# A change to a kernel

A Trainium2 kernel in raw Bass. Each change is traced through the code before it is run; then its result is given, and at the end why.

## The inputs

From the reference program:

~~~python
D_MODEL = 1024
BATCH = 1
SEQ = 512
DEPTH = 2
MLA_HEADS = 8
MLA_Q_LORA = 256
MLA_KV_LORA = 128
MLA_NOPE = 64
MLA_ROPE = 32
MLA_V = 64
DIFF_HEADS = 8
DIFF_HEAD_DIM = 32
DIFF_ROT = DIFF_HEAD_DIM // 4
DIFF_QK = DIFF_HEADS * 2 * DIFF_HEAD_DIM
DIFF_V = DIFF_HEADS * 2 * DIFF_HEAD_DIM
SSM_GROUP = 16
SSM_GROUPS = 32
SSM_WIDTH = SSM_GROUP * SSM_GROUPS
SSM_STATE = 64
N_BRANCH = 3
IN_WIDTH = MLA_Q_LORA + MLA_KV_LORA + MLA_ROPE + 2 * DIFF_QK + DIFF_V + SSM_WIDTH + N_BRANCH * D_MODEL
ROPE_THETA = 500000.0
Q_BLOCK = 128
N_EXPERTS = 32
N_GROUPS = 8
EXPERTS_PER_GROUP = N_EXPERTS // N_GROUPS
TOP_K = 2
EXPERT_FF = 512
MOE_BLOCK = 128
DN_ALPHA = (2 * DEPTH) ** 0.25
DN_BETA = (8 * DEPTH) ** -0.25
LN_EPS = 1e-5
RMS_EPS = 1e-6
kernel_name = "hybrid_mla_diff_s5_moe_deepnorm"
~~~

The reference program's inputs, by name, type and shape:

~~~text
x: float32 [1, 512, 1024]
positions: int32 [1, 512]
w_in: float32 [2, 1024, 5536]
b_gate: float32 [2, 3, 1024]
mla_q_norm: float32 [2, 256]
mla_w_uq: float32 [2, 256, 768]
mla_kv_norm: float32 [2, 128]
mla_w_ukv: float32 [2, 128, 1024]
mla_w_out: float32 [2, 512, 1024]
diff_lambda: float32 [2, 4, 32]
diff_subln: float32 [2, 64]
diff_w_out: float32 [2, 512, 1024]
ssm_a_re: float32 [2, 32, 64]
ssm_a_im: float32 [2, 32, 64]
ssm_log_dt: float32 [2, 32]
ssm_b_re: float32 [2, 32, 64, 16]
ssm_b_im: float32 [2, 32, 64, 16]
ssm_c_re: float32 [2, 32, 16, 64]
ssm_c_im: float32 [2, 32, 16, 64]
ssm_d: float32 [2, 512]
ssm_w_glu: float32 [2, 512, 2048]
w_o: float32 [2, 1024, 1024]
ln_gain: float32 [2, 2, 1024]
ln_bias: float32 [2, 2, 1024]
router_w: float32 [1024, 32]
router_bias: float32 [32]
moe_w_gate: float32 [2, 32, 1024, 512]
moe_w_up: float32 [2, 32, 1024, 512]
moe_w_down: float32 [2, 32, 512, 1024]
~~~

## The kernel

This version passes the check below. Parts that the changes do not touch are left out, as marked.

~~~python
import math
from contextlib import ExitStack
import numpy as np
import concourse.bass as bass
from concourse import mybir
F32 = mybir.dt.float32
I32 = mybir.dt.int32
U32 = mybir.dt.uint32
ALU = mybir.AluOpType
ACT = mybir.ActivationFunctionType
AXX = mybir.AxisListType.X
P = 128
BANK = 512
DEPTH = 2
SEQ = 512
D_MODEL = 1024
TT = SEQ // P
KD = D_MODEL // P
Q_LORA, KV_LORA, ROPE_A, NOPE, V_DIM = 256, 128, 32, 64, 64
HEADS = 8
# ... lines 21 to 25 left out
OFF_SSM = OFF_DIFF + 3 * DIFF_COLS
SSM_W, GROUP, GROUPS, STATES = 512, 16, 32, 64
OFF_GATE = OFF_SSM + SSM_W
STILES = GROUPS * STATES // P
FINE = 32
COARSE = SEQ // FINE
DOUBLINGS = 10
EXPERTS, EGROUPS, EPER, FF = 32, 8, 4, 512
# ... lines 34 to 39 stand in the diff
THETA = 500000.0
NEG = -1e30
# ... lines 42 to 77 left out
def layer_table():
    li = np.array([0.8 - 0.6 * math.exp(-0.3 * l) for l in range(DEPTH)])
# ... lines 80 to 87 stand in the diff
    q_ready=(0, 2, 0, 0, 0, 0), kv_ready=(0, 2, 0, 0, 0, 0), diff_copied=(0, 2, 0, 0, 0, 0),
    diff_ready=(0, 2, 0, 0, 0, 0), max_ready=(0, 6, 0, 0, 0, 0), mix_ready=(0, 8, 0, 0, 0, 0),
    oa_ready=(0, 2, 0, 0, 0, 0), pads_ready=(0, 1, 0, 0, 0, 0), rot_ready=(0, 4, 0, 0, 0, 0),
    scan_ready=(0, 4, 0, 0, 0, 0), h_ready=(0, 4, 0, 0, 0, 0),
# ... lines 92 to 97 stand in the diff
for _b in range(7):
    RAISED[f"full{_b}"] = RAISED[f"b{_b}"]
    RAISED[f"free{_b}"] = RAISED[f"b{_b}"]
RAISED["free7"] = RAISED["b7"]
def at(name, phase, n, step=0):
    v = n
    for k, (ph, steps) in enumerate(STEPS.items()):
# ... lines 105 to 110 stand in the diff
    def reset(self):
        self.eng.sem_clear(self.sem)
        self.n = 0
    def add(self, ins):
        ins.then_inc(self.sem, 1)
        self.n += 1
        return ins
    def wait(self):
        if self.n:
            self.eng.wait_ge(self.sem, self.n)
    def then(self, ins):
        self.add(ins)
        self.wait()
def build(nc, t_in, consts, layer_consts, out):
    ctx = ExitStack()
    sb = ctx.enter_context(nc.sbuf_tensor("sb", [P, 53100], F32))
    psum = ctx.enter_context(nc.psum_tensor("psum", [P, 8, BANK], F32))
    pos_i = ctx.enter_context(nc.sbuf_tensor("pos_i", [P, TT], I32))
    row_x = [ctx.enter_context(nc.sbuf_tensor(f"row_x{i}", [P, 1], U32)) for i in range(2)]
    row_y = [ctx.enter_context(nc.sbuf_tensor(f"row_y{i}", [P, 1], U32)) for i in range(2)]
    row_none = ctx.enter_context(nc.sbuf_tensor("row_none", [P, 1], U32))
# ... lines 132 to 137 stand in the diff
            self.at, self.end = start, end
        def take(self, *dims):
            n = int(np.prod(dims))
            v = sb[:, self.at:self.at + n]
            self.at += n
            assert self.at <= self.end, (self.at, self.end)
            if len(dims) > 1:
                names = "abcd"[:len(dims)]
                spec = " ".join(names)
                v = v.rearrange(f"p ({spec}) -> p {spec}", **dict(zip(names, dims)))
            return v
# ... lines 149 to 152 left out
    ident, ones = const("ident"), const("ones")
    xT = kept.take(KD, SEQ)
    uT = kept.take(4, SEQ)
    yT = kept.take(4, SEQ)
    x_at = kept.at
# ... lines 158 to 170 left out
    a1 = Area(base, 53100)
    wd = a1.take(2, KD, 3 * P)
# ... lines 173 to 178 stand in the diff
    radius, phi = a1.take(STILES), a1.take(STILES)
    bbar = a1.take(2, STILES, GROUP)
    c_nat = a1.take(2, 4, STATES)
# ... lines 182 to 198 left out
    a3 = Area(heads_at, 53100)
    q_h, k_h, v_h = a3.take(TT, 96), a3.take(TT, 96), a3.take(TT, 64)
# ... lines 201 to 207 stand in the diff
    soft = a3.take(12, TT)
    pads = Area(x_at + 2048, x_at + 4096).take(4, 512)
    bT, cT = a3.take(2, 512), a3.take(2, 4, 32)
# ... lines 211 to 228 stand in the diff
    a6 = Area(base, 53100)
    e_down = [a6.take(KF, D_MODEL) for _ in range(2)]
    xg = [a6.take(D_MODEL) for _ in range(2)]
# ... lines 232 to 252 left out
    def sem(name):
        sems[name] = ctx.enter_context(nc.semaphore(name))
        return sems[name]
    setup_in = sem("setup_in")
    setup_ang = sem("setup_ang")
    setup_trig = sem("setup_trig")
    setup_zero = sem("setup_zero")
    layer_first = sem("layer_first").num
    full = [sem(f"full{b}") for b in range(8)]
    free = [sem(f"free{b}") for b in range(8)]
    L = {n: sem(n) for n in RAISED if n[0:4] not in ("full", "free") and not (n[0] == "b" and n[1:].isdigit())}
# ... lines 264 to 272 stand in the diff
    score_ready, pick_ready, slots_ready, xmid_ready = (sem(n) for n in ("score_ready", "pick_ready", "slots_ready", "xmid_ready"))
    layer_last = sem("layer_last").num
    pass_first = sem("pass_first").num
    STAGES = ("idx", "x0", "x1", "gate", "up", "h", "y0", "y1")
    efull = {b: sem(f"efull_{b}") for b in STAGES}
    efree = {b: sem(f"efree_{b}") for b in STAGES}
    ebank = {b: k for k, b in enumerate(STAGES)}
    sel_ready, he_ready, silu_ready, rows_ready = sem("sel_ready"), sem("he_ready"), sem("silu_ready"), sem("rows_ready")
    eg_in, eu_in, ed_in = ([sem(f"{n}_in{i}") for i in range(2)] for n in ("eg", "eu", "ed"))
    pass_last = sem("pass_last").num
    gathered = [sem(f"gathered{i}") for i in range(2)]
    scattered = [sem(f"scattered{i}") for i in range(2)]
    arr = {n: sem(f"arrive_{n}") for n in ("layer", "moe", "pass", "passed", "end")}
    go = {n: sem(f"go_{n}") for n in ("layer", "moe", "pass", "passed", "end")}
    tick = sem("tick")
    chains = {n: sem(f"chain_{n}") for n in ("pe", "act", "dve", "pool")}
    out_done = sem("out_done")
# ... lines 290 to 293 left out
    def host(sp, name, clears, start=True):
# ... lines 295 to 300 left out
    def claim(pe, b, phase, u, step=0):
        v = at(f"free{b}", phase, u, step)
        if not (isinstance(v, int) and v == 0):
            pe.wait_ge(free[b], v)
    def filled(eng, b, phase, u, step=0):
        eng.wait_ge(full[b], at(f"full{b}", phase, u + 1, step))
# ... lines 307 to 312 stand in the diff
    S3 = lambda v, *shape: v.to_broadcast(list(shape))
    ctx.enter_context(nc.allow_non_contiguous_dma(reason="small parameters, a number for each partition"))
    block = ctx.enter_context(nc.Block())
    @block.sync
    def _(sp):
        sp.dma_start(cst, consts).then_inc(setup_in, 16)
        sp.dma_start(x_tok, tok3(x_d[0])).then_inc(setup_in, 16)
        sp.dma_start(pos_i[:], t_in["positions"].rearrange("a (t p) -> p (a t)", p=P)).then_inc(setup_in, 16)
        sp.dma_start(router_w, rows(t_in["router_w"])).then_inc(setup_in, 16)
        sp.dma_start(router_b, bcast(t_in["router_bias"])).then_inc(setup_in, 16)
        sp.wait_ge(setup_in, 80)
        with sp.Fori(0, DEPTH) as l:
            host(sp, "layer", [range(layer_first, layer_last + 1), go["moe"], go["end"]])
            wl = w_in[l]
# ... lines 327 to 342 left out
            sp.dma_start(w_ssm, rows(wl[:, OFF_SSM:OFF_SSM + SSM_W])).then_inc(wssm_in, 16)
            for dst, src in loads:
                sp.dma_start(dst, src).then_inc(small_in, 16)
            sp.dma_start(w_mla, rows(wl[:, 0:MLA_COLS])).then_inc(wmla_in, 16)
            sp.dma_start(uq, rows(t_in["mla_w_uq"][l])).then_inc(wuq_in, 16)
# ... lines 348 to 384 stand in the diff
            filled(sp, 5, "merge", 1, 1)
            sp.wait_ge(L["merged_ready"], at("merged_ready", "merge", 12, 1))
            sp.dma_start(ln_g, bcast(t_in["ln_gain"][l][0])).then_inc(ln_in, 16)
            sp.dma_start(ln_b, bcast(t_in["ln_bias"][l][0])).then_inc(ln_in, 16)
            sp.dma_start(ln2_g, bcast(t_in["ln_gain"][l][1])).then_inc(ln2_in, 16)
            sp.dma_start(ln2_b, bcast(t_in["ln_bias"][l][1])).then_inc(ln2_in, 16)
            def expert_loads(w, names, q):
                for i in range(2):
                    sp.dma_start(w[i], rows(t_in[names[0]][l][2 * q + i])).then_inc(names[1][i], 16)
# ... lines 394 to 399 left out
            sp.dma_start(tok3(x_mid), x_tok).then_inc(xmid_ready, 16)
# ... lines 401 to 403 left out
            with sp.Fori(0, PASSES) as ps:
                with sp.If(most_chosen > ps * SLOTS):
# ... lines 406 to 409 left out
                    with sp.Fori(1, PAIRS) as q:
                        sp.wait_ge(efull["gate"], q)
# ... lines 412 to 429 left out
    def _(pe):
        ch = Chain(pe, chains["pe"])
        pe.wait_ge(setup_in, 80)
        with pe.Fori(0, DEPTH) as l:
# ... lines 434 to 442 left out
            for c in range(4):
# ... lines 444 to 448 left out
                mm.then_inc(full[c], 1)
            pe.wait_ge(wmla_in, 16)
            for t in range(TT):
                for k in range(KD):
                    mm = pe.matmul(psum[:, 4 + t, 0:MLA_COLS], xT[:, k, t * P:(t + 1) * P], w_mla[:, k, :], start=(k == 0), stop=(k == KD - 1))
                mm.then_inc(full[4 + t], 1)
            pe.wait_ge(L["lora_ready"], 1)
            for j in range(3):
# ... lines 457 to 459 left out
                mm.then_inc(full[j], 1)
# ... lines 461 to 463 left out
            with pe.Fori(0, 4) as c:
                par_w = c % 2
                pe.wait_ge(L["pads_ready"], at("pads_ready", "heads", 1, c))
                for i in range(4):
                    claim(pe, 6, "heads", i, c)
                    for j in range(4):
                        mm = pe.transpose(psum[:, 6, j * P:(j + 1) * P], pads[:, i, j * P:(j + 1) * P], ident)
# ... lines 471 to 477 stand in the diff
                            mm = pe.matmul(psum[:, 4, t * 96:(t + 1) * 96], loraT[:, k, t * P:(t + 1) * P],
                                           uq[:, k, bass.ds(h * 96, 96)], start=(k == 0), stop=(k == 1))
                    mm.then_inc(full[4], 1)
# ... lines 481 to 484 left out
                    mm.then_inc(full[5], 1)
                    if hh == 0:
                        pe.wait_ge(L["wd_ready"], at("wd_ready", "heads", 1, c))
                    for i, b in enumerate((6, 4)):
# ... lines 489 to 494 left out
                        mm.then_inc(full[b], 1)
                    pe.wait_ge(L["q_ready"], at("q_ready", "heads", hh + 1, c))
# ... lines 497 to 499 left out
                    mm.then_inc(full[5], 1)
                    pe.wait_ge(L["kv_ready"], at("kv_ready", "heads", hh + 1, c))
# ... lines 502 to 504 left out
                    mm.then_inc(full[6], 1)
                    def scores(q, k, u):
                        for t in range(TT):
# ... lines 508 to 527 stand in the diff
                    emptied(pe, 6, "heads", u6 + 1, c)
                    scores(qT[0:96, :], kT[0:96, :], 0)
                    pe.wait_ge(L["diff_ready"], at("diff_ready", "heads", hh + 1, c))
                    for i, b, u in ((0, 4, u4 + 2), (1, 5, u5 + 2)):
# ... lines 532 to 535 left out
                        mm.then_inc(full[b], 1)
                    for j in range(2):
                        for i in range(2):
                            claim(pe, 6, "heads", u6 + 2 + 2 * j + i, c)
                            if hh == 0 and j == 0 and i == 0:
                                emptied(pe, 6, "heads", 3, c)
# ... lines 542 to 552 stand in the diff
                        pe.wait_ge(L["h_ready"], at("h_ready", "heads", tile + 1, c))
                        if tile == 0:
                            claim(pe, 7, "heads", 0, c)
                        for i in range(2):
                            mm = pe.matmul(psum[32 * tile:32 * tile + 32, 7, :], cT[:, i, tile, :], hst[:, tile % 2, i, :],
# ... lines 558 to 568 stand in the diff
            for i in range(4):
                claim(pe, i, "join", 0)
                for t in range(TT):
                    pe.wait_ge(L["ob_ready"], at("ob_ready", "join", t + 1))
                    mm = pe.transpose(psum[:, i, t * P:(t + 1) * P], ob_tok[:, t, 2 * i:2 * i + 2, :].rearrange("p a b -> p (a b)"), ident)
# ... lines 574 to 595 stand in the diff
                            for k in range(4):
                                mm = pe.matmul(psum[:, 4 + b, :], src[:, k, tok], wy[3][:, k, :], start=(k == 0), stop=(k == 3))
                            mm.then_inc(full[4 + b], 1)
# ... lines 599 to 601 left out
                        mm.then_inc(full[2 + b], 1)
            for k in range(KD):
                claim(pe, k, "tail", 0)
                for t in range(TT):
                    pe.wait_ge(L["merged_ready"], at("merged_ready", "merge", 9 + t, 1))
                    mm = pe.transpose(psum[:, k, t * P:(t + 1) * P], merged[:, t, k * P:(k + 1) * P], ident)
                mm.then_inc(full[k], 1)
            for k in range(KD):
                emptied(pe, k, "tail", 0)
            pe.wait_ge(wo_in, 16)
            for t in range(TT):
                for n in range(2):
# ... lines 614 to 616 left out
                    mm.then_inc(full[b], 1)
            for k in range(KD):
# ... lines 619 to 622 left out
                mm.then_inc(full[k], 1)
# ... lines 624 to 637 left out
            with pe.Fori(0, PASSES) as ps:
                with pe.If(most_chosen > ps * SLOTS):
# ... lines 640 to 656 left out
                    def product(stage, lhs, chunks, w, cols):
                        for k in range(chunks):
                            for i in range(2):
                                half = slice(i * SLOTS, (i + 1) * SLOTS)
# ... lines 661 to 694 left out
    def _(act):
        ch = Chain(act, chains["act"])
        copy = lambda o, i: act.copy(o, i)
# ... lines 698 to 700 left out
        with act.Fori(0, DEPTH) as l:
# ... lines 702 to 729 left out
            for j in range(3):
                filled(act, j, "front", 2)
                copy(loraT[:, j, :], psum[:, j, :]).then_inc(free[j], 1)
            with act.Fori(0, 4) as c:
                ch.reset()
                for i in range(2):
                    filled(act, 6, "heads", i, c)
                    copy(bT[:, i, :], psum[:, 6, :]).then_inc(free[6], 1)
                for i in range(2):
                    filled(act, 6, "heads", 2 + i, c)
                    for j in range(4):
                        ins = copy(cT[:, i, j, :], psum[:, 6, j * 160:j * 160 + 32])
                        if j < 3:
# ... lines 743 to 749 stand in the diff
                        act.wait_ge(krope_ready, 1)
                    ch.add(copy(k_h[:, :, 0:NOPE], kv[:, :, 0:NOPE]))
                    ch.add(copy(k_h[:, :, NOPE:96], krope))
                    copy(v_h, kv[:, :, NOPE:P]).then_inc(free[5], 1)
                    act.drain().then_inc(L["kv_ready"], 1)
                    for i, b in enumerate((6, 4)):
                        filled(act, b, "heads", (u6, u4 + 1)[i], c)
                        copy(d_h[:, 2 * i:2 * i + 2, :], psum[:, b, 0:384].rearrange("p (t n) -> p t n", t=2)).then_inc(free[b], 1)
                    act.drain().then_inc(L["diff_copied"], 1)
                    filled(act, 5, "heads", u5 + 1, c)
                    copy(qT[0:96, :], psum[0:96, 5, :]).then_inc(free[5], 1)
                    filled(act, 4, "heads", u4 + 2, c)
                    copy(dqT[0:64, :], psum[0:64, 4, :]).then_inc(free[4], 1)
                    def take_bu(j):
                        tile = 2 * hh + j
                        for i in range(2):
                            filled(act, 6, "heads", u6 + 2 + 2 * j + i, c)
                            copy(bu[:, tile % 2, i, :], psum[:, 6, :]).then_inc(free[6], 1)
# ... lines 768 to 789 stand in the diff
            act.wait_ge(L["rms_mean"], at("rms_mean", "join", 1))
            act.activation(ms_b, ms_b, ACT.Sqrt).then_inc(L["rms_root"], 1)
# ... lines 792 to 809 stand in the diff
                    act.activation(st[:, t, 14:15], st[:, t, 13:14], ACT.Sqrt).then_inc(L["ln_root"], 1)
            for k in range(0, KD, 2):
                filled(act, k, "tail", 0)
                copy(xT[:, k, :], psum[:, k, :]).then_inc(free[k], 1)
            roots(ln_st, "tail")
            for k in range(0, KD, 2):
                filled(act, k, "tail", 2)
                copy(xT[:, k, :], psum[:, k, :]).then_inc(free[k], 1)
            filled(act, 0, "tail", 3)
            act.activation(sc, psum[:, 0, 0:TT * EXPERTS].rearrange("p (t e) -> p t e", t=TT), ACT.Sigmoid).then_inc(free[0], 1)
            meet(act, "moe")
            most_chosen = act.value_load(most[0:1, 0:1], min_val=0, max_val=SEQ)
            with act.Fori(0, PASSES) as ps:
                with act.If(most_chosen > ps * SLOTS):
                    meet(act, "pass")
                    def take_x(q):
                        act.wait_ge(efull["x0"], q + 1)
                        copy(xgT[:, 0:4, :].rearrange("p a b -> p (a b)"), psum[:, ebank["x0"], :]).then_inc(efree["x0"], 1)
                    take_x(0)
                    with act.Fori(0, PAIRS // 2) as two:
                        for par in range(2):
                            q = two * 2 + par
                            act.wait_ge(efull["gate"], q + 1)
                            act.wait_ge(efree["up"], q + 1)
                            act.activation(silu, psum[:, ebank["gate"], :], ACT.Silu).then_inc(efree["gate"], 1)
                            take_x(q + 1)
                            act.wait_ge(efull["h"], q + 1)
                            copy(hT.rearrange("p a b -> p (a b)"), psum[:, ebank["h"], :]).then_inc(efree["h"], 1)
# ... lines 838 to 845 left out
    def _(v):
        ch = Chain(v, chains["dve"])
        tt, ts, stt = v.tensor_tensor, v.tensor_scalar, v.scalar_tensor_tensor
# ... lines 849 to 853 left out
        ch.then(stt(out=rope_ang[:, 0], in0=rope_ang[:, 1], scalar=-PI_HI, in1=rope_ang[:, 0], op0=ALU.mult, op1=ALU.add))
        ch.then(stt(out=rope_ang[:, 0], in0=rope_ang[:, 1], scalar=-PI_LO, in1=rope_ang[:, 0], op0=ALU.mult, op1=ALU.add))
# ... lines 856 to 866 left out
        with v.Fori(0, DEPTH) as l:
# ... lines 868 to 898 left out
            ch.add(tt(krope[:, :, 0:16], rtmp[:, 0, :, 0:16], rtmp[:, 1, :, 16:32], ALU.subtract))
            ch.then(tt(krope[:, :, 16:32], rtmp[:, 0, :, 16:32], rtmp[:, 1, :, 0:16], ALU.add))
            v.sem_inc(krope_ready, 1)
# ... lines 902 to 908 stand in the diff
                    ch.add(v.tensor_copy(q_h[:, :, 0:NOPE], q[:, :, 0:NOPE]))
                    ch.add(tt(t0, q[:, :, NOPE:96], cc_a.rearrange("p t a b -> p t (a b)"), ALU.mult))
# ... lines 911 to 915 left out
                    v.wait_ge(L["diff_copied"], at("diff_copied", "heads", hh + 1, c))
# ... lines 917 to 936 left out
                    def scans(j):
                        tile = 2 * hh + j
                        v.wait_ge(L["rot_ready"], at("rot_ready", "heads", tile + 1, c))
                        emptied(v, 6, "heads", u6 + 3 + 2 * j, c)
# ... lines 941 to 955 stand in the diff
                    filled(v, 5, "heads", u5 + 2, c)
# ... lines 957 to 968 left out
                    emptied(v, 3, "heads", us + 2, c)
                    ch.then(v.reciprocal(soft[:, 9:11, :], soft[:, 4:6, :]))
# ... lines 971 to 983 stand in the diff
                    v.sem_inc(free[6], 1)
# ... lines 985 to 1005 left out
            with v.Fori(0, 2) as n:
                ch.reset()
                for i in range(3):
# ... lines 1009 to 1025 stand in the diff
                x = x_tok[:, t, :]
                for i in range(2):
# ... lines 1028 to 1039 left out
            for k in range(1, KD, 2):
                filled(v, k, "tail", 0)
                v.tensor_copy(xT[:, k, :], psum[:, k, :]).then_inc(free[k], 1)
# ... lines 1043 to 1051 left out
            for k in range(1, KD, 2):
                filled(v, k, "tail", 2)
                v.tensor_copy(xT[:, k, :], psum[:, k, :]).then_inc(free[k], 1)
# ... lines 1055 to 1110 left out
            with v.Fori(0, PASSES) as ps:
                with v.If(most_chosen > ps * SLOTS):
# ... lines 1113 to 1116 left out
                    def take_rows(q, par, column, rows_to):
                        for i in range(2):
                            half, at_ = slice(i * SLOTS, (i + 1) * SLOTS), 8 * par + 2 * i + column
# ... lines 1120 to 1163 left out
    def _(g):
        ch = Chain(g, chains["pool"])
        tt, ts = g.tensor_tensor, g.tensor_scalar
        g.wait_ge(setup_in, 80)
        ch.then(ts(row_none[:], const("tok")[:, 0:1], FAR, None, ALU.add))
        with g.Fori(0, DEPTH) as l:
# ... lines 1170 to 1240 left out
            with g.Fori(0, 4) as c:
# ... lines 1242 to 1255 left out
                def back(tile):
                    g.wait_ge(L["scan_ready"], at("scan_ready", "heads", tile + 1, c))
                    cos, sin, gr, gi = rot[:, tile % 2, 0], rot[:, tile % 2, 1], gsc[:, 0], gsc[:, 1]
# ... lines 1259 to 1276 left out
                g.sem_inc(L["pads_ready"], 1)
# ... lines 1278 to 1344 left out
~~~

## The check

Each version is built for the chip and then run in the instruction-level simulator with its race detector on. The run must end, and the outputs must be finite and agree with the reference within bounds. A version can fail by a data race, a semaphore race, a deadlock, NaN or inf, wrong values, a read of memory that it has not written, or a refusal by the build. The simulator fills memory that was never written with NaN and refuses most reads of bytes that still belong to an earlier tile.

## Change 1, to the kernel above

~~~diff
--- before.py
+++ after.py
@@ -34,6 +34,7 @@
 KF = FF // P
 SLOTS = P // 2
 PASSES = SEQ // SLOTS
+GATE_W = 3 * D_MODEL // HEADS
 PAIRS = EXPERTS // 2
 ALPHA = (2 * DEPTH) ** 0.25
 LN_EPS, RMS_EPS, SUB_EPS = 1e-5, 1e-6, 1e-5
@@ -80,8 +81,8 @@
     return np.broadcast_to(np.stack([li, 1.0 - li], 1)[:, None, :], (DEPTH, P, 2)).astype(np.float32).copy()
 STEPS = dict(front=1, heads=4, join=1, merge=2, tail=1, last=1)
 RAISED = dict(
-    b0=(3, 6, 1, 6, 4, 0), b1=(3, 6, 1, 6, 4, 0), b2=(3, 6, 1, 6, 3, 0), b3=(2, 6, 1, 6, 3, 0),
-    b4=(2, 15, 0, 2, 3, 0), b5=(2, 14, 0, 2, 3, 0), b6=(2, 20, 0, 0, 3, 0), full7=(2, 0, 0, 0, 3, 0),
+    b0=(3, 6, 1, 0, 4, 0), b1=(3, 6, 1, 0, 4, 0), b2=(3, 6, 1, 6, 3, 0), b3=(2, 6, 1, 6, 3, 0),
+    b4=(2, 17, 0, 2, 3, 0), b5=(2, 18, 0, 2, 3, 0), b6=(2, 22, 0, 0, 3, 0), full7=(2, 0, 0, 0, 3, 0),
     b7=(2, 1, 0, 0, 3, 0),
     sq_sums=(1, 0, 0, 0, 0, 0), rms_mean=(1, 0, 1, 0, 0, 0), rms_root=(1, 0, 1, 0, 0, 0),
     lora_ready=(1, 0, 0, 0, 0, 0),
@@ -92,6 +93,7 @@
     h_used=(0, 4, 0, 0, 0, 0), wd_ready=(0, 1, 0, 0, 0, 0),
     ob_ready=(0, 0, 4, 0, 0, 0), gelu_done=(0, 0, 1, 0, 0, 0),
     y_ready=(0, 1, 0, 0, 0, 0), g_used=(0, 4, 0, 0, 0, 0),
+    gate_room=(2, 8, 0, 0, 0, 0),
     merged_ready=(0, 0, 0, 12, 0, 0),
     ln_var=(0, 0, 0, 0, 4, 4), ln_root=(0, 0, 0, 0, 4, 4), ln_ready=(0, 0, 0, 0, 4, 4),
 )
@@ -105,6 +107,11 @@
         if ph == phase:
             return v + step * RAISED[name][k]
         v += steps * RAISED[name][k]
+BASE4, BASE5, BASE6 = (0, 8), (0, 9), (4, 13)
+GATE_AT = ((5, 3), (4, 5), (5, 6), (6, 7))
+def gate_at(hh, t):
+    b, u = GATE_AT[t]
+    return b, {4: BASE4, 5: BASE5, 6: BASE6}[b][hh] + u
 class Chain:
     def __init__(self, eng, sem):
         self.eng, self.sem, self.n = eng, sem, 0
@@ -132,6 +139,7 @@
     most = ctx.enter_context(nc.sbuf_tensor("most", [P, 1], I32))
     x_old = nc.dram_tensor("x_old", [SEQ, D_MODEL], F32, kind="Internal").ap()
     x_mid = nc.dram_tensor("x_mid", [SEQ, D_MODEL], F32, kind="Internal").ap()
+    gates_d = nc.dram_tensor("gates_d", [SEQ, 3 * D_MODEL], F32, kind="Internal").ap()
     y_moe = nc.dram_tensor("y_moe", [2 * SEQ, D_MODEL], F32, kind="Internal").ap()
     class Area:
         def __init__(self, start, end):
@@ -173,6 +181,7 @@
     uq, ukv = a1.take(2, HEADS * 96), a1.take(HEADS * 128)
     loraT = a1.take(3, SEQ)
     krope = a1.take(TT, ROPE_A)
+    norms_at = a1.at
     qn_bc, kvn_bc, subln = a1.take(Q_LORA), a1.take(KV_LORA), a1.take(2 * HD)
     lam_in = a1.take(4, HD)
     a_re, a_im, dt_, inv_a = (a1.take(STILES) for _ in range(4))
@@ -201,7 +210,13 @@
     qT, kT = a3.take(SEQ), a3.take(SEQ)
     d_h = a3.take(TT, 3 * 64)
     dqT, dkT = a3.take(SEQ), a3.take(SEQ)
-    p1, p2, pT = a3.take(TT, SEQ), a3.take(TT, SEQ), a3.take(TT, SEQ)
+    p1, p2, pT = (a3.take(P * TT * (TT + 1) // 2) for _ in range(3))
+    def causal_part(p, t, a=0, b=None):
+        start = P * t * (t + 1) // 2
+        return p[:, start + a:start + (b if b else (t + 1) * P)]
+    gw = a3.take(KD, GATE_W)
+    gb = Area(norms_at, norms_at + Q_LORA + KV_LORA).take(GATE_W)
+    gout = a3.take(2, GATE_W)
     oa_tok = a3.take(TT, P)
     tmp_h = a3.take(4, TT * 32)
     tmp_o = a3.take(TT, 64)
@@ -211,18 +226,17 @@
     rot = a3.take(2, 2, SEQ)
     rtm = a3.take(2, SEQ)
     bu = a3.take(2, 2, SEQ)
-    xab, xrot = a3.take(2, SEQ), a3.take(2, SEQ)
+    xab = a3.take(2, SEQ)
     gsc = a3.take(2, SEQ)
     hst = a3.take(2, 2, SEQ)
     a4 = Area(base, 53100)
     merged = a4.take(TT, D_MODEL)
     w_o = a4.take(KD, D_MODEL)
     m_at = a4.at
-    wg = [a4.take(KD, BANK) for _ in range(3)]
+    gates = a4.take(TT, 3 * D_MODEL)
     wy = [a4.take(4, BANK) for _ in range(4)]
-    sg = a4.take(4, BANK)
+    sg = a4.take(2, BANK)
     mtmp = a4.take(BANK)
-    bias_g = Area(x_at - 4096, x_at).take(3, BANK)
     a5 = Area(a4.at, 53100)
     ln_g, ln_b = a5.take(D_MODEL), a5.take(D_MODEL)
     ln_st, ln2_st = a5.take(TT, 16), a5.take(TT, 16)
@@ -264,9 +278,9 @@
     small_in, wssm_in, wmla_in, wuq_in = sem("small_in"), sem("wssm_in"), sem("wmla_in"), sem("wuq_in")
     wd_in = [sem(f"wd_in{i}") for i in range(2)]
     x_saved, wo_in, x_back, ln_in, ln2_in, y_in_s = (sem(n) for n in ("x_saved", "wo_in", "x_back", "ln_in", "ln2_in", "y_in_s"))
-    wg_in = [sem(f"wg_in{i}") for i in range(3)]
+    gw_in, gates_saved = sem("gw_in"), sem("gates_saved")
+    gates_in = [sem(f"gates_in{i}") for i in range(3)]
     wy_in = [sem(f"wy_in{i}") for i in range(4)]
-    bg_in = sem("bg_in")
     dt_ready, lam_ready, lam_exp, ang_ready, trig_ready, inv_ready, coef_ready = (
         sem(n) for n in ("dt_ready", "lam_ready", "lam_exp", "ang_ready", "trig_ready", "inv_ready", "coef_ready"))
     krope_ready, subln_ready = sem("krope_ready"), sem("subln_ready")
@@ -307,6 +321,7 @@
     def emptied(eng, b, phase, u, step=0):
         eng.wait_ge(free[b], at(f"free{b}", phase, u + 1, step))
     x_d, w_in = t_in["x"], t_in["w_in"]
+    b_gate_flat = t_in["b_gate"].rearrange("l a b -> l (a b)")
     tok3 = lambda d: d.rearrange("(t p) d -> p t d", p=P)
     rows = lambda d: d.rearrange("(k p) n -> p k n", p=P)
     bcast = lambda d: d.partition_broadcast(P)
@@ -348,37 +363,55 @@
             sp.dma_start(ukv, t_in["mla_w_ukv"][l]).then_inc(wuq_in, 16)
             sp.dma_start(tok3(x_old), x_tok).then_inc(x_saved, 16)
             diff_w = wl[:, OFF_DIFF:OFF_SSM].rearrange("(k p) (s c n) -> c s p k n", p=P, s=3, n=P)
+            def load_diff(c, par):
+                for i in range(3):
+                    sp.dma_start(wd[:, par, :, i * P:(i + 1) * P], diff_w[c, i]).then_inc(wd_in[par], 16)
+            def load_gate(b):
+                sp.dma_start(gw, rows(wl[:, bass.ds(b * GATE_W + OFF_GATE, GATE_W)])).then_inc(gw_in, 16)
+                sp.dma_start(gb[0:1, :], b_gate_flat[bass.ds(l, 1), bass.ds(b * GATE_W, GATE_W)]).then_inc(gw_in, 16)
+            def serve_heads(c, par, last):
+                sp.wait_ge(wd_in[par], 48 * (c // 2 + 1))
+                sp.sem_inc(L["wd_ready"], 1)
+                for hh in range(2):
+                    for t in range(TT):
+                        b, u = gate_at(hh, t)
+                        emptied(sp, b, "heads", u, c)
+                        sp.dma_start(gates_d[t * P:(t + 1) * P, bass.ds(c * 2 * GATE_W + hh * GATE_W, GATE_W)], gout[:, t % 2, :]).then_inc(gates_saved, 16)
+                        if hh == 1 and t == 0 and not last:
+                            load_diff(c + 2, par)
+                        if t == TT - 1 and not (last and par == 1 and hh == 1):
+                            load_gate(2 * c + hh + 1)
+                        sp.wait_ge(gates_saved, c * 128 + 16 * (4 * hh + t + 1))
+                        sp.sem_inc(L["gate_room"], 1)
+            for c in range(2):
+                load_diff(c, c)
+            sp.wait_ge(L["pads_ready"], at("pads_ready", "heads", 1))
+            sp.wait_ge(krope_ready, 1)
+            load_gate(0)
+            for _i in range(2):
+                sp.sem_inc(L["gate_room"], 1)
             for c in range(4):
-                srcs = [diff_w[c, s] for s in range(3)]
-                if c >= 2:
-                    sp.wait_ge(wd_in[c % 2], 48)
-                    sp.sem_inc(L["wd_ready"], 1)
-                    filled(sp, 4, "heads", 8, c - 2)
-                for s in range(3):
-                    sp.dma_start(wd[:, c % 2, :, s * P:(s + 1) * P], srcs[s]).then_inc(wd_in[c % 2], 16)
-            for c in (2, 3):
-                sp.wait_ge(wd_in[c % 2], 96)
-                sp.sem_inc(L["wd_ready"], 1)
+                serve_heads(c, c % 2, c >= 2)
+            def load_branch(i, n):
+                w2 = [rows(t_in["mla_w_out"][l]), rows(t_in["diff_w_out"][l]), rows(t_in["ssm_w_glu"][l])][i]
+                if n:
+                    filled(sp, 3, "merge", 2 * i + 1, 0)
+                sp.dma_start(wy[i], w2[:, :, n * BANK:(n + 1) * BANK]).then_inc(wy_in[i], 16)
+                if i == 2:
+                    sp.dma_start(wy[3], w2[:, :, D_MODEL + n * BANK:D_MODEL + (n + 1) * BANK]).then_inc(wy_in[3], 16)
             sp.wait_ge(L["gelu_done"], at("gelu_done", "join", 1))
             for b in range(4):
                 emptied(sp, b, "join", 0)
-            for n in range(2):
-                half = slice(n * BANK, (n + 1) * BANK)
-                for i in range(3):
-                    if n:
-                        filled(sp, 1, "merge", 2 * i + 1, 0)
-                        filled(sp, 3, "merge", 2 * i + 1, 0)
-                    col = OFF_GATE + i * D_MODEL + n * BANK
-                    sp.dma_start(wg[i], rows(wl[:, col:col + BANK])).then_inc(wg_in[i], 16)
-                    sp.dma_start(bias_g[0:1, i, :], t_in["b_gate"][l][i:i + 1, half]).then_inc(bg_in, 16)
-                    w2 = [rows(t_in["mla_w_out"][l]), rows(t_in["diff_w_out"][l]), rows(t_in["ssm_w_glu"][l])][i]
-                    sp.dma_start(wy[i], w2[:, :, half]).then_inc(wy_in[i], 16)
-                    if i == 2:
-                        if n:
-                            filled(sp, 5, "merge", 1, 0)
-                        sp.dma_start(wy[3], w2[:, :, D_MODEL + n * BANK:D_MODEL + (n + 1) * BANK]).then_inc(wy_in[3], 16)
-                if n == 0:
-                    sp.dma_start(w_o, rows(t_in["w_o"][l])).then_inc(wo_in, 16)
+            for i in range(3):
+                col = slice(i * D_MODEL, (i + 1) * D_MODEL)
+                if i == 0:
+                    load_branch(0, 0)
+                sp.dma_start(gates[:, :, col], tok3(gates_d[:, col])).then_inc(gates_in[i], 16)
+                if i:
+                    load_branch(i, 0)
+            sp.dma_start(w_o, rows(t_in["w_o"][l])).then_inc(wo_in, 16)
+            for i in range(3):
+                load_branch(i, 1)
             filled(sp, 3, "merge", 5, 1)
             sp.wait_ge(x_saved, 16)
             sp.dma_start(x_tok, tok3(x_old)).then_inc(x_back, 16)
@@ -471,7 +504,7 @@
                     mm.then_inc(full[6], 1)
                 for hh in range(2):
                     h = 2 * c + hh
-                    u4, u5, u6, us = 7 * hh, 7 * hh, 4 + 8 * hh, 3 * hh
+                    u4, u5, u6, us = BASE4[hh], BASE5[hh], BASE6[hh], 3 * hh
                     claim(pe, 4, "heads", u4, c)
                     for t in range(TT):
                         for k in range(2):
@@ -508,20 +541,29 @@
                             claim(pe, t, "heads", us + u, c)
                             pe.matmul(psum[:, t, 0:(t + 1) * P], q[:, t * P:(t + 1) * P], k[:, 0:(t + 1) * P],
                                       start=True, stop=True).then_inc(full[t], 1)
+                    def gate_tile(t):
+                        if t == 0:
+                            pe.wait_ge(gw_in, h * 32 + 32)
+                        b, u = gate_at(hh, t)
+                        claim(pe, b, "heads", u, c)
+                        dst = psum[:, b, 0:GATE_W]
+                        for k in range(KD):
+                            pe.matmul(dst, xT[:, k, t * P:(t + 1) * P], gw[:, k, :], start=(k == 0), stop=False)
+                        pe.matmul(dst, ones[0:1, :], gb[0:1, :], start=False, stop=True).then_inc(full[b], 1)
                     def attend(p, v, first4, first5, last6, ready):
                         for t in range(TT):
                             b, u = (4, first4 + t // 2) if t % 2 == 0 else (5, first5 + t // 2)
                             ready(t)
                             claim(pe, b, "heads", u, c)
                             for kb in range(t + 1):
-                                mm = pe.transpose(psum[:, b, kb * P:(kb + 1) * P], p[:, t, kb * P:(kb + 1) * P], ident)
+                                mm = pe.transpose(psum[:, b, kb * P:(kb + 1) * P], causal_part(p, t, kb * P, (kb + 1) * P), ident)
                             mm.then_inc(full[b], 1)
                         claim(pe, 6, "heads", last6, c)
                         for t in range(TT):
                             b, u = (4, first4 + t // 2) if t % 2 == 0 else (5, first5 + t // 2)
                             emptied(pe, b, "heads", u, c)
                             for kb in range(t + 1):
-                                mm = pe.matmul(psum[:, 6, t * 64:(t + 1) * 64], pT[:, t, kb * P:(kb + 1) * P], v(kb),
+                                mm = pe.matmul(psum[:, 6, t * 64:(t + 1) * 64], causal_part(pT, t, kb * P, (kb + 1) * P), v(kb),
                                                start=(kb == 0), stop=(kb == t))
                         mm.then_inc(full[6], 1)
                     emptied(pe, 5, "heads", u5 + 1, c)
@@ -542,11 +584,13 @@
                             tile = 2 * hh + j
                             pe.matmul(psum[:, 6, :], bT[:, i, tile * P:(tile + 1) * P], uT[:, bass.ds(c, 1), :].rearrange("p a n -> p (a n)"),
                                       start=True, stop=True).then_inc(full[6], 1)
-                    attend(p1, lambda kb: v_h[:, kb, :], u4 + 3, u5 + 3, u6 + 6,
+                    gate_tile(0)
+                    attend(p1, lambda kb: v_h[:, kb, :], u4 + 3, u5 + 4, u6 + 6,
                            lambda t: emptied(pe, t, "heads", us, c))
                     emptied(pe, 4, "heads", u4 + 2, c)
                     emptied(pe, 5, "heads", u5 + 2, c)
                     scores(dqT[0:32, :], dkT[0:32, :], 1)
+                    gate_tile(1)
                     scores(dqT[32:64, :], dkT[32:64, :], 2)
                     def c_products(j):
                         tile = 2 * hh + j
@@ -558,11 +602,13 @@
                                            start=(i == 0), stop=(i == 1))
                         mm.then_inc(L["h_used"], 1)
                     c_products(0)
-                    attend(p1, lambda kb: d_h[:, kb, 128:192], u4 + 5, u5 + 5, u6 + 7,
+                    gate_tile(2)
+                    gate_tile(3)
+                    attend(p1, lambda kb: d_h[:, kb, 128:192], u4 + 6, u5 + 7, u6 + 8,
                            lambda t: pe.wait_ge(L["mix_ready"], at("mix_ready", "heads", 4 * hh + t + 1, c)))
                     c_products(1)
                 pe.wait_ge(L["oa_ready"], at("oa_ready", "heads", 2, c))
-                claim(pe, 4, "heads", 14, c)
+                claim(pe, 4, "heads", 16, c)
                 for t in range(TT):
                     mm = pe.transpose(psum[:, 4, t * P:(t + 1) * P], oa_tok[:, t, :], ident)
                 mm.then_inc(full[4], 1)
@@ -574,22 +620,16 @@
                 mm.then_inc(full[i], 1)
             for i in range(4):
                 emptied(pe, i, "join", 0)
-            emptied(pe, 4, "heads", 14, 3)
+            emptied(pe, 4, "heads", 16, 3)
             pe.wait_ge(L["gelu_done"], at("gelu_done", "join", 1))
             with pe.Fori(0, 2) as n:
-                pe.wait_ge(bg_in, n * 48 + 48)
                 for i in range(3):
-                    pe.wait_ge(wg_in[i], n * 16 + 16)
                     pe.wait_ge(wy_in[i], n * 16 + 16)
                     if i == 2:
                         pe.wait_ge(wy_in[3], n * 16 + 16)
                     for t in range(TT):
                         tok = slice(t * P, (t + 1) * P)
                         b, u = t % 2, 2 * i + t // 2
-                        claim(pe, b, "merge", u, n)
-                        for k in range(KD):
-                            pe.matmul(psum[:, b, :], xT[:, k, tok], wg[i][:, k, :], start=(k == 0), stop=False)
-                        pe.matmul(psum[:, b, :], ones[0:1, :], bias_g[0:1, i, :], start=False, stop=True).then_inc(full[b], 1)
                         src = (oaT, obT, yT)[i]
                         if i == 2:
                             claim(pe, 4 + b, "merge", t // 2, n)
@@ -743,7 +783,7 @@
                             ch.add(ins)
                     ins.then_inc(free[6], 1)
                 for hh in range(2):
-                    u4, u5, u6, us = 7 * hh, 7 * hh, 4 + 8 * hh, 3 * hh
+                    u4, u5, u6, us = BASE4[hh], BASE5[hh], BASE6[hh], 3 * hh
                     filled(act, 5, "heads", u5, c)
                     kv = psum[:, 5, :].rearrange("p (t n) -> p t n", t=TT)
                     if hh == 0:
@@ -768,22 +808,31 @@
                     def exps(n, p, scale):
                         act.wait_ge(L["max_ready"], at("max_ready", "heads", us + n + 1, c))
                         for t in range(TT):
-                            act.activation(p[:, t, 0:(t + 1) * P], psum[:, t, 0:(t + 1) * P], ACT.Exp, bias=soft[:, n, t:t + 1],
+                            act.activation(causal_part(p, t), psum[:, t, 0:(t + 1) * P], ACT.Exp, bias=soft[:, n, t:t + 1],
                                            scale=scale, accum_out=soft[:, 3 + n, t:t + 1]).then_inc(free[t], 1)
                     def take_p(b, u, t):
                         filled(act, b, "heads", u, c)
-                        copy(pT[:, t, 0:(t + 1) * P], psum[:, b, 0:(t + 1) * P]).then_inc(free[b], 1)
+                        copy(causal_part(pT, t), psum[:, b, 0:(t + 1) * P]).then_inc(free[b], 1)
+                    def take_gate(t):
+                        b, u = gate_at(hh, t)
+                        filled(act, b, "heads", u, c)
+                        act.wait_ge(L["gate_room"], at("gate_room", "heads", 4 * hh + t - 1, c))
+                        act.activation(gout[:, t % 2, :], psum[:, b, 0:GATE_W], ACT.Sigmoid).then_inc(free[b], 1)
                     take_bu(0)
                     exps(0, p1, SCALE_A)
                     take_bu(1)
+                    take_gate(0)
                     for t in range(TT):
-                        take_p(4 + t % 2, 7 * hh + 3 + t // 2, t)
+                        take_p(4 + t % 2, (u4 + 3, u5 + 4)[t % 2] + t // 2, t)
                     exps(1, p1, SCALE_B)
+                    take_gate(1)
                     exps(2, p2, SCALE_B)
+                    take_gate(2)
+                    take_gate(3)
                     filled(act, 6, "heads", u6 + 6, c)
                     for t in (1, 3):
-                        take_p(5, u5 + 5 + t // 2, t)
-                filled(act, 4, "heads", 14, c)
+                        take_p(5, u5 + 7 + t // 2, t)
+                filled(act, 4, "heads", 16, c)
                 act.wait_ge(x_saved, 16)
                 copy(oaT[:, bass.ds(c, 1), :].rearrange("p a n -> p (a n)"), psum[:, 4, :]).then_inc(free[4], 1)
             ch.reset()
@@ -792,18 +841,11 @@
             act.wait_ge(L["y_ready"], at("y_ready", "join", 0))
             act.activation(yT, yT, ACT.Gelu_apprx_tanh).then_inc(L["gelu_done"], 1)
             with act.Fori(0, 2) as n:
-                for i in range(3):
-                    for t in range(TT):
-                        b, u = t % 2, 2 * i + t // 2
-                        g = 4 * i + t
-                        filled(act, b, "merge", u, n)
-                        if g >= 2:
-                            act.wait_ge(L["merged_ready"], at("merged_ready", "merge", g - 1, n))
-                        act.activation(sg[:, b, :], psum[:, b, :], ACT.Sigmoid).then_inc(free[b], 1)
-                        if i == 2:
-                            filled(act, 4 + b, "merge", t // 2, n)
-                            act.activation(sg[:, 2 + b, :], psum[:, 4 + b, :], ACT.Sigmoid).then_inc(free[4 + b], 1)
-                act.wait_ge(L["merged_ready"], at("merged_ready", "merge", 12, n))
+                for t in range(TT):
+                    b = t % 2
+                    filled(act, 4 + b, "merge", t // 2, n)
+                    act.wait_ge(L["merged_ready"], at("merged_ready", "merge", 7 + t, n))
+                    act.activation(sg[:, b, :], psum[:, 4 + b, :], ACT.Sigmoid).then_inc(free[4 + b], 1)
             def roots(st, phase):
                 for t in range(TT):
                     act.wait_ge(L["ln_var"], at("ln_var", phase, t + 1))
@@ -902,7 +944,7 @@
             with v.Fori(0, 4) as c:
                 ch.reset()
                 for hh in range(2):
-                    u4, u5, u6, us = 7 * hh, 7 * hh, 4 + 8 * hh, 3 * hh
+                    u4, u5, u6, us = BASE4[hh], BASE5[hh], BASE6[hh], 3 * hh
                     filled(v, 4, "heads", u4, c)
                     q = psum[:, 4, 0:384].rearrange("p (t n) -> p t n", t=TT)
                     t0, t1 = (tmp_h[:, i].rearrange("p (t n) -> p t n", t=TT) for i in range(2))
@@ -941,15 +983,15 @@
                         cos, sin, br, bi = rot[:, tile % 2, 0], rot[:, tile % 2, 1], bu[:, tile % 2, 0], bu[:, tile % 2, 1]
                         ch.add(tt(xab[:, 0], br, cos, ALU.mult))
                         ch.then(tt(xab[:, 1], bi, sin, ALU.mult))
-                        ch.then(tt(xrot[:, 0], xab[:, 0], xab[:, 1], ALU.add))
-                        ch.add(tt(xab[:, 0], bi, cos, ALU.mult))
-                        ch.then(tt(xab[:, 1], br, sin, ALU.mult))
-                        ch.then(tt(xrot[:, 1], xab[:, 0], xab[:, 1], ALU.subtract))
+                        ch.add(tt(xab[:, 0], xab[:, 0], xab[:, 1], ALU.add))
+                        ch.add(tt(bi, bi, cos, ALU.mult))
+                        ch.then(tt(br, br, sin, ALU.mult))
+                        ch.then(tt(bi, bi, br, ALU.subtract))
                         if tile > 0:
                             v.wait_ge(L["g_used"], at("g_used", "heads", tile, c))
                         r = S3(radius[:, bass.ds(4 * c + tile, 1)], P, SEQ)
                         for i in range(2):
-                            ch.add(v.tensor_tensor_scan(gsc[:, i, :], r, xrot[:, i, :], 0.0, ALU.mult, ALU.add))
+                            ch.add(v.tensor_tensor_scan(gsc[:, i, :], r, (xab[:, 0], bi)[i], 0.0, ALU.mult, ALU.add))
                         ch.wait()
                         v.sem_inc(L["scan_ready"], 1)
                     maxima(0, SCALE_A)
@@ -971,13 +1013,13 @@
                     ch.then(ts(soft[:, 11, :], soft[:, 10, :], lam[:, 0:1], None, ALU.mult))
                     for t in range(TT):
                         w = (t + 1) * P
-                        ch.then(ts(p2[:, t, 0:w], p2[:, t, 0:w], soft[:, 11, t:t + 1], None, ALU.mult))
-                        ch.then(stt(out=p1[:, t, 0:w], in0=p1[:, t, 0:w], scalar=soft[:, 9, t:t + 1], in1=p2[:, t, 0:w], op0=ALU.mult, op1=ALU.subtract))
+                        ch.then(ts(causal_part(p2, t), causal_part(p2, t), soft[:, 11, t:t + 1], None, ALU.mult))
+                        ch.then(stt(out=causal_part(p1, t), in0=causal_part(p1, t), scalar=soft[:, 9, t:t + 1], in1=causal_part(p2, t), op0=ALU.mult, op1=ALU.subtract))
                         v.sem_inc(L["mix_ready"], 1)
                     for t in (0, 2):
-                        filled(v, 4, "heads", u4 + 5 + t // 2, c)
-                        v.tensor_copy(pT[:, t, 0:(t + 1) * P], psum[:, 4, 0:(t + 1) * P]).then_inc(free[4], 1)
-                    filled(v, 6, "heads", u6 + 7, c)
+                        filled(v, 4, "heads", u4 + 6 + t // 2, c)
+                        v.tensor_copy(causal_part(pT, t), psum[:, 4, 0:(t + 1) * P]).then_inc(free[4], 1)
+                    filled(v, 6, "heads", u6 + 8, c)
                     o = psum[:, 6, 0:256].rearrange("p (t n) -> p t n", t=TT)
                     ob = ob_tok[:, :, bass.ds(2 * c + hh, 1), :].rearrange("p t a n -> p t (a n)")
                     ch.then(v.tensor_copy(tmp_o, o))
@@ -1009,17 +1051,22 @@
                     for t in range(TT):
                         b, u = t % 2, 2 * i + t // 2
                         m = merged[:, t, bass.ds(n * BANK, BANK)]
-                        emptied(v, b, "merge", u, n)
+                        gate = gates[:, t, bass.ds(n * BANK + i * D_MODEL, BANK)]
+                        if t == 0:
+                            v.wait_ge(gates_in[i], 16)
                         filled(v, 2 + b, "merge", u, n)
                         if i == 0:
-                            tt(m, sg[:, b, :], psum[:, 2 + b, :], ALU.mult).then_inc(free[2 + b], 1)
-                            v.wait_ge(free[2 + b], at(f"free{2 + b}", "merge", u + 1, n))
+                            ch.then(tt(m, gate, psum[:, 2 + b, :], ALU.mult))
+                            v.sem_inc(free[2 + b], 1)
+                        elif i == 1:
+                            ch.then(tt(mtmp, gate, psum[:, 2 + b, :], ALU.mult))
+                            v.sem_inc(free[2 + b], 1)
+                            ch.then(tt(m, m, mtmp, ALU.add))
                         else:
+                            emptied(v, 4 + b, "merge", t // 2, n)
                             ch.then(tt(mtmp, sg[:, b, :], psum[:, 2 + b, :], ALU.mult))
                             v.sem_inc(free[2 + b], 1)
-                            if i == 2:
-                                emptied(v, 4 + b, "merge", t // 2, n)
-                                ch.then(tt(mtmp, mtmp, sg[:, 2 + b, :], ALU.mult))
+                            ch.then(tt(mtmp, mtmp, gate, ALU.mult))
                             ch.then(tt(m, m, mtmp, ALU.add))
                         v.sem_inc(L["merged_ready"], 1)
             def layernorm(st, g, b, t, phase):
~~~

### Trace

1. Hunks in order.
- `GATE_W` = 384; `RAISED`: b0, b1 merge 6→0; heads b4 15→17, b5 14→18, b6 20→22; new `gate_room=(2, 8, ...)`.
- `BASE4/5/6`, `GATE_AT`, `gate_at`: bank and use index of each gate tile.
- New DRAM `gates_d`; `norms_at`.
- a3: p1, p2, pT packed to 1280 floats; new `gw`, `gout`; `gb` aliases `qn_bc`, `kvn_bc`; `xrot` removed.
- a4: `wg`, `bias_g` removed; `gates` added; `sg` halved.
- Semaphores `gw_in`, `gates_saved`, `gates_in`; `wg_in`, `bg_in` removed.
- sp: `serve_heads`, `load_gate`, `load_branch`.
- pe: `gate_tile`, shifted indices, merge gate matmuls removed.
- act: `take_gate`, shifted indices, shorter merge loop.
- v: in-place rotation in `bu`, shifted indices, merge reads `gates`.

2. Do the bank counts agree? Bank 4 per head: u4 q, +1 diff, +2 dqT, +3/+4 attend, +5 gate 1, +6/+7 attend: 8 uses; 16 plus oa at index 16 gives 17. Bank 5: +0 kv, +1 qT, +2, +3 gate 0, +4/+5 attend, +6 gate 2, +7/+8 attend: 9, total 18. Bank 6: 4 pads, then +0 diff, +1, +2..5 bu, +6 attend, +7 gate 3, +8 attend: 9, total 22, `BASE6` = (4, 13). PE program order follows these indices. act's `take_p` uses u4+3, u5+4, then u5+7; v uses u4+6 and u6+8. All consistent.

3. `gate_room` values. `take_gate` waits `at("gate_room", "heads", 4*hh+t-1, c)` = (g−1) + 2 + 8c, with g = 4hh+t: n + 1·2 for the front phase, so g+1+8c. sp raises 2 at the start, then one after each saved tile, so the value is 2 + k once k tiles are saved. For global tile G = 8c+g the wait G+1 = 2+k gives k = G−1: tiles 0..G−2 saved. Slot `t % 2` was last used by tile G−2. G=0 waits 1, G=2 waits 3 (tile 0 saved), G=31 waits 32 (tiles 0..29 saved). The overwrite of `gout` is ordered behind the DMA read. Each increment is a unit step from one sequencer, so each value has one source.

4. `gates_saved`. sp issues one save, then `sp.wait_ge(gates_saved, c*128 + 16*(4*hh+t+1))` before the next: 16, 32, ..., 512. One transfer in flight at a time. The save follows `emptied(sp, b, "heads", u, c)`, whose increment is attached to the Sigmoid that writes `gout`. Columns c·768 + hh·384 = h·384 cover 0..3072, matching `load_gate(b)` columns and the flat bias. The reload `gates[:, :, col]` comes after the wait for 512.

5. `gw`, `gb`, `gw_in`. PE waits h·32+32: 32 for h=0, 256 for h=7. `load_gate(2c+hh+1)` is issued after `emptied` of gate tile 3, which follows that tile's `full[6]`; the Trainium skill (PSUM) states matmuls complete in program order, so all four tiles have finished reading `gw` and `gb`. PE's wait for 32(h+1) has passed before the next pair is issued, so no later increment can meet it. The last load is skipped for c=3, hh=1; for c=2, par=0, so `load_gate(6)` runs. First load: `gb` overwrites partition 0 of `qn_bc` and `kvn_bc` (256+128 = 384 floats). It waits on `krope_ready`, raised by v at the end of its front section, and `pads_ready` value 1. The readers of the norms and the front tenants of `gw`'s bytes are in lines left out; the printed lines show no conflict.

6. `wd`. c=0: wait 48 on `wd_in[0]`; c=2: 96; c=3: 96 on `wd_in[1]`. `load_diff(c+2, par)` comes after `emptied` of gate 0 at hh=1 (bank 5, index 12), whose matmuls follow the hh=1 diff products on PE. The earlier wait of 48 precedes the reload. `wd_ready` for c+1 rises after all gates of c are saved, which PE produces within chunk c: no cycle.

7. Can the new act order deadlock? PE: bu, gate0 (claim bank 5 index +3 needs v's release of +2), attend. v's `filled(v, 5, "heads", u5+2, c)` stands after `maxima(0)`; the old attend claimed +3 behind the same release. act: exps0, take_bu(1), take_gate(0), take_p. PE's bu matmuls for j=1 need take_bu(1) of i=0, which follows exps0, as before. gate1 claims bank 4 index +5, freed by take_p t=2; act takes it after exps(1), and scores 2 needs only exps(1) frees. gate2 follows `c_products(0)`, needing `h_ready` tile 2hh; act's take_gate(2) blocks after exps(2). `h_ready` needs v's scans(0) and g's `back`, neither printed as depending on anything act does after exps(2). v's order of scans and maxima is left out. gate3 claims bank 6 index +7 after release of +6; the releasing engine's lines are left out, and act's own `filled(act, 6, ..., u6+6)` frees nothing. The old attend needed that same release before its matmuls, though after the `mix_ready` waits. Here it is needed before them; `mix_ready` comes from v without needing further PE work, so wherever v releases +6 before u4+6, no cycle forms. `gate_room` for tile G needs act's earlier tiles, saved by sp, and at the start sp's waits for `pads_ready` and `krope_ready`.

8. In-place scan. After `ch.then` on xab[:,1], four... three `add`s and a wait: xab0 += xab1; bi *= cos; br *= sin; wait; bi −= br. The earlier reads of br and bi finished at the first wait, so the overwrites are ordered. Values: xab0 = br·cos + bi·sin, bi = bi·cos − br·sin, equal to the old `xrot`. Correction of count: the group is two `add`s and one `then`. The scan now reads `bu` slot tile%2. When does act rewrite it? take_bu for tile+2 follows PE's bu matmul in the next head, which follows c_products of that tile, which waits `h_ready`, behind `scan_ready`, raised after `ch.wait()`. c_products(1) closes hh before the next bu matmuls. Ordered.

9. Packed buffers. `causal_part(p, t)` starts at 0, 128, 384, 768, ends at 1280. With a=0, b=128 `b` is truthy; b=None yields (t+1)·128. Parts are disjoint. v's write of pT t=0 in the second attend follows `full[4]`, after the first attend's matmuls.

10. Space. a3: −2304 −1024 +3072 +768 = +512 floats. a4: `gates` 12288 equals three `wg`; `sg` shrinks 1024. The a3 total cannot be formed without `heads_at`.

11. Merge. a4 loads follow `gelu_done` and the join releases, as before; `gates` sits where `wg` sat. `filled(sp, 3, "merge", 2i+1, 0)` marks t=3 of branch i. For i=2, the removed `filled(sp, 5, "merge", 1, 0)` guarded `wy[3]`: PE issues the bank 4+b matmuls on `wy[3]` before `mm.then_inc(full[2+b], 1)`, so `full[3]` covers them by matmul order. act waits `merged_ready` 7+t+12n: tile g=8+t needs g−2 done, count g−1 = 7+t. `sg[:, b]` is safe; v reads it after `emptied(v, 4+b)`. The removed final act wait for 12: the next act work waits `full[k]` in tail, which needs `merged_ready` 9+t of step 1. The removed bank 0/1 merge claims leave tail claims at counts recomputed by `at`. xT's overwrite in tail is far behind the gate matmuls. v waits `gates_in[i]` 16 at t=0. `tt(m, gate, psum)` has one PSUM input, legal. New semaphores lie between `layer_first` and `layer_last`, so they are cleared per layer.

12. Weighing. No printed line yields a fault. The riskiest new access is the first `load_gate(0)` over the norm vectors and a3 bytes, closed by `sp.wait_ge(krope_ready, 1)` and the `pads_ready` wait as far as printed; next is the `gout` reuse, closed by the `gate_room` wait. The 512 extra floats in a3 remain unmeasured. The forecast is a pass.

Verdict before the run: it passes the check (chance of passing: 66 in 100).

### Result

The version passed the check.

## Why change 1 passed

A near version failed with a data race:

~~~text
PsumBankConflict: PSUM bank conflict (core 0): DVE READ(psum) and the earlier PE WRITE(psum) both use PSUM bank 0, partitions 0-31, and nothing orders them: the earlier instruction is PE instruction #232 and engine DVE is only synchronized with PE instructions through #222.
Prior Instruction I-1064 :  PE Matmult out=[dt.float32@psum_set+128:[[4096, 128], [1, 384]]] in=[dt.float32@sb_set+39363:[[53100, 128], [1, 384]], dt.float32@sb_set+3928:[[53100, 128], [1, 128]]] start_tensor_calc=False stop_tensor_calc=False tile_size=(128, 128) tile_position=(0, 0) 
[cut]
~~~

From that version to this one (the hunks that bear on the fault; 11 others are left out):

~~~diff
--- before.py
+++ after.py
@@ -83,5 +83,5 @@
 RAISED = dict(
     b0=(3, 6, 1, 0, 4, 0), b1=(3, 6, 1, 0, 4, 0), b2=(3, 6, 1, 6, 3, 0), b3=(2, 6, 1, 6, 3, 0),
-    b4=(2, 15, 0, 2, 3, 0), b5=(2, 14, 0, 2, 3, 0), b6=(2, 20, 0, 0, 3, 0), full7=(2, 0, 0, 0, 3, 0),
+    b4=(2, 17, 0, 2, 3, 0), b5=(2, 18, 0, 2, 3, 0), b6=(2, 22, 0, 0, 3, 0), full7=(2, 0, 0, 0, 3, 0),
     b7=(2, 1, 0, 0, 3, 0),
     sq_sums=(1, 0, 0, 0, 0, 0), rms_mean=(1, 0, 1, 0, 0, 0), rms_root=(1, 0, 1, 0, 0, 0),
@@ -108,4 +108,9 @@
             return v + step * RAISED[name][k]
         v += steps * RAISED[name][k]
+BASE4, BASE5, BASE6 = (0, 8), (0, 9), (4, 13)
+GATE_AT = ((5, 3), (4, 5), (5, 6), (6, 7))
+def gate_at(hh, t):
+    b, u = GATE_AT[t]
+    return b, {4: BASE4, 5: BASE5, 6: BASE6}[b][hh] + u
 class Chain:
     def __init__(self, eng, sem):
@@ -539,10 +545,10 @@
                         if t == 0:
                             pe.wait_ge(gw_in, h * 32 + 32)
-                        if hh or t:
-                            pe.wait_ge(L["gate_taken"], at("gate_taken", "heads", 4 * hh + t, c))
-                        dst = psum[:, 0, P:P + GATE_W]
+                        b, u = gate_at(hh, t)
+                        claim(pe, b, "heads", u, c)
+                        dst = psum[:, b, 0:GATE_W]
                         for k in range(KD):
                             pe.matmul(dst, xT[:, k, t * P:(t + 1) * P], gw[:, k, :], start=(k == 0), stop=False)
-                        pe.matmul(dst, ones[0:1, :], gb[0:1, :], start=False, stop=True).then_inc(L["gate_full"], 1)
+                        pe.matmul(dst, ones[0:1, :], gb[0:1, :], start=False, stop=True).then_inc(full[b], 1)
                     def attend(p, v, first4, first5, last6, ready):
                         for t in range(TT):
@@ -817,5 +824,5 @@
                     take_gate(0)
                     for t in range(TT):
-                        take_p(4 + t % 2, 7 * hh + 3 + t // 2, t)
+                        take_p(4 + t % 2, (u4 + 3, u5 + 4)[t % 2] + t // 2, t)
                     exps(1, p1, SCALE_B)
                     take_gate(1)
~~~

The riskiest place was the PSUM target of the new gate matmuls. Here `gate_tile` takes `b, u = gate_at(hh, t)`, waits in `claim(pe, b, "heads", u, c)` and writes `psum[:, b, 0:GATE_W]`, so each gate tile is one numbered use of bank 4, 5 or 6, and no other engine is in that bank meanwhile. The counts rise with it: 15+2 = 17, 14+4 = 18, 20+2 = 22.

The near version wrote `psum[:, 0, P:P + GATE_W]`, ordered only by `gate_full`, `gate_taken` and `gw_in`. The message's I-1064 matches: offset +128, 384 columns, bank 0. That bank also holds score tile t=0 in columns 0:128. The DVE reader is cut from the message; it is likely `maxima`, whose body is left out. DVE was synchronized with PE only through #222, and the gate matmul is #232.

The rule comes from the message, and the Trainium skill ("PSUM — Partial Sum Buffer") agrees: two engines in one bank and quadrant collide even at disjoint columns, raising an error and mostly corrupting reads. In the passing kernel the printed heads-phase writes to bank 0 are the `scores` matmuls, protected by `claim(pe, t, "heads", us + u, c)`. Neither version was run on a chip.

The trace in hindsight. Step 2 decided it: its recount of 17, 18 and 22 uses shows each gate tile holding its bank alone, though the closing step ranked `load_gate(0)` as riskier. Two statements are false, neither bearing on the verdict. Step 8 first counts three `add`s in the rotation group; there are two `add`s and one `then`, as the step itself corrects. Step 7 says the `bu` matmuls for j=1 need `take_bu(1)` of i=0; only the second does, since the first claims use u6+4 and needs only the release of u6+3 by `take_bu(0)`. Steps 5 and 7 rested on left-out lines: the readers of `qn_bc` and `kvn_bc`, the earlier tenants of `gw`, the order of v's calls and the release of bank 6 use +6. Step 8's chain from `scan_ready` to `h_ready` assumed the left-out increment. The result settles these for the simulator: the extra 512 floats of a3 fit, the first `load_gate(0)` raised no race, and no deadlock formed.

To carry over. When a change adds matmuls into PSUM, check that each new output enters the wait chain of the whole bank it lands in; free columns beside a live tile give no safety against another engine's read. Then recount every later use index and per-step total of that bank on each engine.
